# A change to a kernel

A Trainium2 kernel in Tile for eight cores. Each change is traced through the code before it is run; then its result is given, and at the end why.

## The inputs

From the reference program:

~~~python
D_MODEL = 2048
BATCH = 1
SEQ = 512
DEPTH = 1
D_SSM = D_MODEL // 2
D_ATT = D_MODEL - D_SSM
SSM_HEADDIM = 64
SSM_HEADS = D_SSM // SSM_HEADDIM
SSM_GROUPS = 2
SSM_HPG = SSM_HEADS // SSM_GROUPS
SSM_STATE = 128
CONV_WIDTH = 4
CHUNK = 128
D_CONV = D_SSM + 2 * SSM_GROUPS * SSM_STATE
ATT_HEADDIM = 64
ATT_HEADS = D_ATT // ATT_HEADDIM
ATT_KV_HEADS = 2
ATT_QPK = ATT_HEADS // ATT_KV_HEADS
WINDOW = 128
D_KV = ATT_KV_HEADS * ATT_HEADDIM
PEER_HEADS = 8
PEER_KEYS = 128
PEER_EXPERTS = PEER_KEYS * PEER_KEYS
PEER_TOPK = 16
PEER_QDIM = 256
PEER_HALF = PEER_QDIM // 2
PEER_TOKEN_BLOCK = 128
N_MOD = 6
ALPHA = (2.0 * DEPTH) ** 0.25
BETA = (8.0 * DEPTH) ** -0.25
EPS = 1e-5
SPLIT_IDX = (D_SSM,
             D_SSM + D_CONV,
             D_SSM + D_CONV + SSM_HEADS,
             D_SSM + D_CONV + SSM_HEADS + D_ATT,
             D_SSM + D_CONV + SSM_HEADS + D_ATT + D_KV)
D_IN = SPLIT_IDX[-1] + D_KV
kernel_name = "hybrid_ssd_swa_peer_deepnorm_adaln"
~~~

The reference program's inputs, by name, type and shape, before any split over the cores:

~~~text
x: bfloat16 [1, 512, 2048]
c: bfloat16 [1, 2048]
w_ada: bfloat16 [1, 2048, 12288]
b_ada: bfloat16 [1, 12288]
w_in: bfloat16 [1, 2048, 3856]
conv_w: bfloat16 [1, 4, 1536]
conv_b: bfloat16 [1, 1536]
dt_bias: bfloat16 [1, 16]
a_log: bfloat16 [1, 16]
d_skip: bfloat16 [1, 16]
ssm_norm_g: bfloat16 [1, 1024]
attn_sinks: bfloat16 [1, 16]
attn_norm_g: bfloat16 [1, 1024]
w_out: bfloat16 [1, 2048, 2048]
ln1_g: bfloat16 [1, 2048]
ln1_b: bfloat16 [1, 2048]
peer_w_q: bfloat16 [1, 2048, 2048]
peer_sub_keys: bfloat16 [1, 8, 2, 128, 128]
peer_u: bfloat16 [1, 16384, 2048]
peer_v: bfloat16 [1, 16384, 2048]
ln2_g: bfloat16 [1, 2048]
ln2_b: bfloat16 [1, 2048]
~~~

## The kernel

This version passes the check below. Parts that the changes do not touch are left out, as marked.

~~~python
from concourse import mybir
import concourse.bass as bass
from concourse.masks import make_identity
BF = mybir.dt.bfloat16
F32 = mybir.dt.float32
U32 = mybir.dt.uint32
A = mybir.AluOpType
AF = mybir.ActivationFunctionType
AX = mybir.AxisListType
PSUM = bass.MemoryType.PSUM
GROUPS = [list(range(8))]
ALPHA = 2.0 ** 0.25
EPS = 1e-5
NEG = -1.0e30
ds = bass.ds
def input_shard_spec():
    every = ("core_a", "core_b", "hbm")
    return {
        "peer_u": (None, every, None),
        "peer_v": (None, every, None),
        "peer_w_q": (None, None, every),
        "peer_sub_keys": (None, every, None, None, None),
    }
def kernel(tc, ins, outs):
# ... lines 25 to 27 left out
    V, S, T, PO = nc.vector, nc.scalar, nc.tensor, nc.gpsimd
    out = outs[0][0]
    def exchange(dst, src, **kw):
        with tc.collective(replica_groups=GROUPS, shared_outs=[dst], sems=1) as cc:
            (sem,) = cc.sems
            inc = cc.remote_dma_broadcast_einops(dst, src, remote_sem=sem, **kw)
            cc.wait_inc(sem, inc, acquire=[dst])
    from contextlib import ExitStack
    root = ExitStack()
    with root:
        const = root.enter_context(tc.tile_pool(name="const", bufs=1))
        big = root.enter_context(tc.tile_pool(name="big", bufs=1))
        wst = root.enter_context(tc.tile_pool(name="wst", bufs=3))
        pmm = root.enter_context(tc.tile_pool(name="pmm", bufs=3, space=PSUM))
        ptp = root.enter_context(tc.tile_pool(name="ptp", bufs=1, space=PSUM))
        put = root.enter_context(tc.tile_pool(name="put", bufs=2, space=PSUM))
        psm = root.enter_context(tc.tile_pool(name="psm", bufs=2, space=PSUM))
        def mm():
            return pmm.tile([128, 512], F32, name="mm", tag="mm")
        def tp():
            return ptp.tile([128, 1024], BF, name="tp", tag="tp")
        def ut():
            return put.tile([128, 1024], BF, name="ut", tag="ut")
        def sm():
            return psm.tile([128, 512], F32, name="sm", tag="sm")
        bulk = []
        def load2(dst, src):
            for k in (0, 8):
                load(dst[:, k:k + 8], src[:, k:k + 8])
        def load(dst, src, depth=2):
            d = nc.sync.dma_start(out=dst, in_=src)
            if len(bulk) >= depth:
                tc.add_manual_dep(d.ins, bulk[-depth].ins.name, mybir.DependencyInfo(mybir.DependencyClass.Sync, mybir.DependencyReason.DATA), reason="few loads in flight")
            bulk.append(d)
        c_sb = const.tile([128, 16], BF, name="c_sb")
        nc.sync.dma_start(out=c_sb[:], in_=ins["c"][0].rearrange("(p k) -> p k", k=16))
        wada = ins["w_ada"][0].rearrange("(p k) n -> p k n", k=16)
        def load_wada(j):
            t = wst.tile([128, 16, 256], BF, name="wa", tag="wa")
            load2(t[:], wada[:, :, ds(pid * 256 + j * 2048, 256)])
            return t
        brow = const.tile([32, 128], BF, name="brow")
        S.dma_start(out=brow[:], in_=ins["b_ada"][0, 0:4096].rearrange("(a b) -> a b", b=128))
        vrow = const.tile([76, 128], BF, name="vrow")
        S.dma_start(out=vrow[0:48, :], in_=ins["conv_w"][0].rearrange("w (b f) -> (w b) f", f=128))
        S.dma_start(out=vrow[48:60, :], in_=ins["conv_b"][0].rearrange("(b f) -> b f", f=128))
        S.dma_start(out=vrow[60:68, :], in_=ins["ssm_norm_g"][0].rearrange("(b f) -> b f", f=128))
        S.dma_start(out=vrow[68:76, :], in_=ins["attn_norm_g"][0].rearrange("(b f) -> b f", f=128))
        wa = [load_wada(0)]
        rows8 = const.tile([8, 8, 256], BF, name="rows8")
# ... lines 78 to 82 left out
        xp = [big.tile([128, 2, 2048], BF, name=f"xp{h}", tag=f"xp{h}") for h in range(2)]
# ... lines 84 to 86 left out
        wi = [big.tile([128, 16, 128], BF, name=f"wi{j}", tag=f"wi{j}") for j in range(4)]
        OZ, OX, OSH, OD, OQ = 0, 1024, 2048, 2560, 2576
# ... lines 89 to 92 left out
        wdt = const.tile([128, 16, 2], BF, name="wdt")
        nc.sync.dma_start(out=wdt[:], in_=win[:, :, ds(pid * 2 + OD, 2)])
        head2 = const.tile([128, 3, 2], BF, name="head2")
        for j, n in enumerate(("dt_bias", "a_log", "attn_sinks")):
            nc.sync.dma_start(out=head2[:, j, :], in_=ins[n][:, ds(pid * 2, 2)].to_broadcast([128, 2]))
        dsk = const.tile([128, 1], BF, name="dsk")
# ... lines 99 to 101 left out
        uT = [big.tile([128, 16, 128], BF, name=f"uT{e}", tag=f"u{e}") for e in range(16)]
        u_in = ins["peer_u"][0]
        def load_u(*es):
            for e in es:
                load(uT[e][:].rearrange("p k e -> p (k e)"), u_in[e * 128:(e + 1) * 128, :])
        ident = const.tile([128, 128], BF, name="ident")
        make_identity(nc, ident[:])
        tri = const.tile([128, 128], F32, name="tri")
        PO.memset(tri[:], 1.0)
        PO.affine_select(out=tri[:], in_=tri[:], pattern=[[1, 128]], compare_op=A.is_ge, fill=0.0, base=0, channel_multiplier=-1)
        cmask = const.tile([128, 128], BF, name="cmask")
        PO.memset(cmask[:], 0.0)
        PO.affine_select(out=cmask[:], in_=cmask[:], pattern=[[1, 128]], compare_op=A.is_ge, fill=NEG, base=0, channel_multiplier=-1)
        band = const.tile([128, 256], BF, name="band")
        PO.memset(band[:], 0.0)
        PO.affine_select(out=band[:, 0:128], in_=band[:, 0:128], pattern=[[1, 128]], compare_op=A.is_gt, fill=NEG, base=0, channel_multiplier=-1)
        PO.affine_select(out=band[:, 128:256], in_=band[:, 128:256], pattern=[[-1, 128]], compare_op=A.is_ge, fill=NEG, base=0, channel_multiplier=1)
        exp8 = const.tile([8, 128], BF, name="exp8")
        PO.memset(exp8[:], 1.0)
        PO.affine_select(out=exp8[:], in_=exp8[:], pattern=[[1, 128]], compare_op=A.is_ge, fill=0.0, base=0, channel_multiplier=-16)
        PO.affine_select(out=exp8[:], in_=exp8[:], pattern=[[-1, 128]], compare_op=A.is_ge, fill=0.0, base=15, channel_multiplier=16)
        q16 = const.tile([128, 16], F32, name="q16")
        V.tensor_reduce(out=q16[:], in_=ident[:].rearrange("p (r q) -> p q r", q=16), axis=AX.X, op=A.add)
        zfold = const.tile([128, 240], BF, name="zfold")
        V.memset(zfold[:], 0.0)
        V.tensor_copy(out=zfold[:, 112:128], in_=q16[:])
        bsum = const.tile([128, 8, 16], F32, name="bsum")
        V.tensor_scalar(out=bsum[:], in0=q16[:].unsqueeze(1).to_broadcast([128, 8, 16]), scalar1=1.0 / 2048, scalar2=None, op0=A.mult)
        ones = const.tile([128, 1], BF, name="ones")
        V.memset(ones[:], 1.0)
        epsc = const.tile([128, 1], F32, name="epsc")
        V.memset(epsc[:], EPS)
        onesf = const.tile([128, 128], F32, name="onesf")
        V.memset(onesf[:], 1.0)
        onesq = const.tile([128, 128], BF, name="onesq")
        V.memset(onesq[:], 1.0)
        negs = const.tile([128, 128], BF, name="negs")
        V.memset(negs[:], NEG)
        nbsum = const.tile([128, 128], F32, name="nbsum")
        V.tensor_scalar(out=nbsum[:], in0=bsum[:].rearrange("p a b -> p (a b)"), scalar1=-1.0, scalar2=None, op0=A.mult)
        mhalf = const.tile([128, 8], F32, name="mhalf")
        V.memset(mhalf[:], -0.5)
        x_own = const.tile([128, 4, 256], BF, name="x_own")
        lnv = const.tile([128, 4, 256], F32, name="lnv")
        modr = const.tile([128, 4, 256], F32, name="modr")
        keysT = const.tile([128, 2, 128], BF, name="keysT")
        u1s = const.tile([128, 4, 256], F32, name="u1s")
        rn = const.tile([128, 4, 4], F32, name="rn")
        front = ExitStack()
        mid = root.enter_context(tc.tile_pool(name="mid", bufs=1))
        midt = root.enter_context(tc.tile_pool(name="midt", bufs=2))
        fp = front.enter_context(tc.tile_pool(name="front", bufs=1))
        ft = front.enter_context(tc.tile_pool(name="ftmp", bufs=2))
        kraw = fp.tile([128, 2, 128], BF, name="kraw")
# ... lines 156 to 160 left out
        wo = wst.tile([128, 2, 2048], BF, name="wo", tag="wa")
        for j in (4, 5):
            t = big.tile([128, 16, 256], BF, name="wax", tag=f"xp{j - 4}")
# ... lines 164 to 172 left out
        selk = fp.tile([128, 2, 64], BF, name="selk")
        for h in range(2):
            V.tensor_copy(out=selk[:, h, :], in_=ident[:, ds(grp * 64, 64)])
        def proj(j):
            p = mm()
            for k in range(16):
                T.matmul(p[:], lhsT=wi[j][:, k, :], rhs=hT[:, k, :], start=(k == 0), stop=(k == 15))
            return p
        pre = [fp.tile([128, 515], BF, name=f"pre{j}", tag=f"pre{j}") for j in range(3)]
        for j in range(3):
            PO.memset(pre[j][:, 0:3], 0.0)
        diagw = fp.tile([128, 12, 128], BF, name="diagw")
        def make_diag(j):
            for w in range(4 * j, 4 * j + 4):
                V.tensor_scalar(out=diagw[:, w, :], in0=ident[:], scalar1=cols[:, w:w + 1], scalar2=None, op0=A.mult)
        conv = {}
        def do_conv(j, nm):
            p2 = mm()
            for w in range(4):
                T.matmul(p2[:], lhsT=diagw[:, 4 * j + w, :], rhs=pre[j][:, w:w + 512], start=(w == 0), stop=(w == 3))
            t = fp.tile([128, 512], BF, name=f"cv{nm}")
            S.activation(out=t[:], in_=p2[:], func=AF.Silu, bias=cols[:, 12 + j:13 + j])
            conv[nm] = t
        def run(*gens):
            gens = list(gens)
            while gens:
                for g in list(gens):
                    if next(g, "end") == "end":
                        gens.remove(g)
        def take(g, n):
            for _ in range(n):
                next(g, None)
                yield
        fill_on = ["v", "s"]
        def u_filler():
            for e in range(16):
                for b in range(2):
                    pt = ut()
                    for k in range(8):
                        T.transpose(pt[:, k * 128:k * 128 + 128], uT[e][:, b * 8 + k, :], ident[:])
                    o = uT[e][:, b * 8:b * 8 + 8, :].rearrange("p k e -> p (k e)")
                    if fill_on[(2 * e + b) % len(fill_on)] == "v":
                        V.tensor_copy(out=o, in_=pt[:])
                    else:
                        S.copy(out=o, in_=pt[:])
                    yield
        def warm(n):
            p = mm()
            for _ in range(n):
                T.matmul(p[:], lhsT=ident[:], rhs=wo[:, 0, 0:512], start=True, stop=True)
        def expand_rows():
            for j in range(4):
                p = ptp.tile([128, 512], F32, name="tpf", tag="tp") if j == 0 else mm()
                T.matmul(p[:, 0:256], lhsT=exp8[:], rhs=rows8[:, j, :], start=True, stop=True)
                T.matmul(p[:, 256:512], lhsT=exp8[:], rhs=rows8[:, 4 + j, :], start=True, stop=True)
                V.tensor_copy(out=lnv[:, j, :], in_=p[:, 0:256])
                V.tensor_copy(out=modr[:, j, :], in_=p[:, 256:512])
        def mods():
            m2c = fp.tile([128, 8], F32, name="m2c")
            mhl = fp.tile([128, 2, 8], BF, name="mhl")
            for part in range(2):
                pc2 = put.tile([128, 512], F32, name="utf", tag="ut")
                for c in range(4):
                    j, h = 2 + 2 * part + c // 2, c % 2
                    for k in range(16):
                        T.matmul(pc2[:, c:c + 1], lhsT=wa[j][:, k, h * 128:h * 128 + 128], rhs=sc[:, k:k + 1], start=(k == 0), stop=(k == 15))
                V.tensor_copy(out=m2c[:, 4 * part:4 * part + 4], in_=pc2[:, 0:4])
                yield
            V.tensor_copy(out=mhl[:, 0], in_=m2c[:])
            V.tensor_tensor(out=mhl[:, 1], in0=m2c[:], in1=mhl[:, 0], op=A.subtract)
            mod2 = big.tile([16, 4, 256], F32, name="mod2", tag="wi2")
            for b in range(2):
                p = sm()
                for c in range(4):
                    for w in range(2):
                        T.matmul(p[0:16, c * 128:c * 128 + 128], lhsT=mhl[:, w, 4 * b + c:4 * b + c + 1].to_broadcast([128, 16]), rhs=ident[:], start=(w == 0), stop=(w == 1))
                S.copy(out=mod2[:, 2 * b:2 * b + 2, :].rearrange("p j f -> p (j f)"), in_=p[0:16, :])
                yield
            pt = tp()
            for c in range(2):
                T.transpose(pt[:, c * 128:c * 128 + 128], kraw[:, c, :], ident[:])
            V.tensor_copy(out=keysT[:].rearrange("p c n -> p (c n)"), in_=pt[:, 0:256])
            modx = big.tile([128, 4, 256], F32, name="modx", tag="recv")
            exchange(modx[:], mod2[:], repeat="R q j f -> S (R q) j f")
            yield
            for j in range(4):
                V.tensor_tensor(out=modr[:, j], in0=modr[:, j], in1=modx[:, j], op=A.add)
            V.scalar_tensor_tensor(out=G2[:], in0=modr[:, 2, :], scalar=1.0, in1=lnv[:, 0, :], op0=A.add, op1=A.mult)
            V.scalar_tensor_tensor(out=B2[:], in0=modr[:, 2, :], scalar=1.0, in1=lnv[:, 1, :], op0=A.add, op1=A.mult)
            V.tensor_tensor(out=B2[:], in0=B2[:], in1=modr[:, 1, :], op=A.add)
            V.tensor_scalar(out=lnv[:, 0:2, :], in0=lnv[:, 0:2, :], scalar1=ALPHA, scalar2=None, op0=A.mult)
        G2 = const.tile([128, 256], F32, name="G2")
        B2 = const.tile([128, 256], F32, name="B2")
        zs = fp.tile([128, 512], F32, name="zs")
        yg = mid.tile([128, 2, 512], BF, name="yg")
        sq = fp.tile([128, 2, 512], BF, name="sq")
        dtb = fp.tile([128, 4, 2], F32, name="dtb")
        zc = fp.tile([128, 1], F32, name="zc")
        edec = big.tile([128, 2, 8, 128], BF, name="edec", tag="wi0")
        st = {}
        ebc, dec = edec[:, 0], edec[:, 1]
        def small(name, n):
            return fp.tile([128, n], F32, name=name)
        def ssm_dt():
# ... lines 277 to 279 left out
            V.tensor_scalar(out=absx[:, 8:10], in0=head2[:, 1, :], scalar1=-1.0, scalar2=None, op0=A.mult)
            S.activation(out=ex[:], in_=absx[:], func=AF.Exp, scale=-1.0, bias=zc[:])
            S.activation(out=lx[:], in_=ex[:, 0:8], func=AF.Ln, bias=1.0)
            dt = fp.tile([128, 4, 2], F32, name="dt")
            av = fp.tile([128, 4, 2], F32, name="av")
            st.update(dt=dt, av8=av[:].rearrange("p c h -> p (c h)"))
            yield
            V.scalar_tensor_tensor(out=dt[:].rearrange("p c h -> p (c h)"), in0=dt8, scalar=0.0, in1=lx[:], op0=A.max, op1=A.add)
            V.scalar_tensor_tensor(out=av[:], in0=dt[:], scalar=-1.0, in1=ex[:, 8:10].unsqueeze(1).to_broadcast([128, 4, 2]), op0=A.mult, op1=A.mult)
            st["pac"] = pac = sm()
            T.matmul(pac[:, 0:8], lhsT=tri[:], rhs=st["av8"], start=True, stop=True)
            T.matmul(pac[:, 8:16], lhsT=onesf[:], rhs=st["av8"], start=True, stop=True)
            yield
            acum, nacum = small("acum", 16), small("nacum", 8)
            dte, dtx = small("dte", 8), small("dtx", 16)
            st.update(nacum=nacum, dtx=dtx)
            V.tensor_copy(out=acum[:], in_=pac[:, 0:16])
            V.tensor_tensor(out=dte[:], in0=acum[:, 8:16], in1=acum[:, 0:8], op=A.subtract)
            S.activation(out=dtx[:, 8:16], in_=acum[:, 8:16], func=AF.Exp)
            S.activation(out=dtx[:, 0:8], in_=dte[:], func=AF.Exp)
            V.tensor_scalar(out=nacum[:], in0=acum[:, 0:8], scalar1=-1.0, scalar2=None, op0=A.mult)
        def ssm_tokens():
            st["pt"] = pt = tp()
            for c in range(4):
                T.transpose(pt[:, c * 128:c * 128 + 128], conv["xs"][:, c * 128:c * 128 + 128], ident[:])
                T.transpose(pt[:, 512 + c * 128:512 + c * 128 + 128], conv["B"][:, c * 128:c * 128 + 128], ident[:])
        def ssm_tokens_out():
            st["Btok"] = fp.tile([128, 4, 128], BF, name="Btok", tag="shr")
            V.tensor_copy(out=st["Btok"][:].rearrange("p c n -> p (c n)"), in_=st["pt"][:, 512:1024])
            st["xdt"] = fp.tile([128, 8, 64], BF, name="xdt")
            V.tensor_tensor(out=st["xdt"][:], in0=st["pt"][:, 0:512].rearrange("p (a f) -> p a f", f=64), in1=st["dt"][:].rearrange("p c h -> p (c h)").unsqueeze(2).to_broadcast([128, 8, 64]), op=A.mult)
        def ssm_decay(half):
            av8 = st["av8"]
            pb, pm = mm(), sm()
            pbv = pb[:].rearrange("p (a l) -> p a l", a=4)
            pmv = pm[:].rearrange("p (a l) -> p a l", a=4)
            for b in range(4):
                ch = half * 4 + b
                T.matmul(pbv[:, b, :], lhsT=av8[:, ch:ch + 1].to_broadcast([128, 128]), rhs=tri[:], start=True, stop=True)
            for b in range(4):
                ch = half * 4 + b
                T.matmul(pmv[:, b, :], lhsT=av8[:, ch:ch + 1].to_broadcast([128, 128]), rhs=tri[:], start=True, stop=False)
                T.matmul(pmv[:, b, :], lhsT=ident[:], rhs=cmask[:], start=False, stop=True)
            yield
            S.activation(out=ebc[:, half * 4:half * 4 + 4, :], in_=pbv[:, :, :], func=AF.Exp)
            for b in range(4):
                ch = half * 4 + b
                S.activation(out=dec[:, ch, :], in_=pmv[:, b, :], func=AF.Exp, bias=st["nacum"][:, ch:ch + 1])
        def ssm_cb():
            st["pcb"] = pcb = put.tile([128, 512], F32, name="utf", tag="ut")
            for c in range(4):
                T.matmul(pcb[:, c * 128:c * 128 + 128], lhsT=conv["B"][:, c * 128:c * 128 + 128], rhs=conv["C"][:, c * 128:c * 128 + 128], start=True, stop=True)
        def ssm_states():
            xde = fp.tile([128, 8, 64], BF, name="xde", tag="pre0")
            V.tensor_tensor(out=xde[:], in0=st["xdt"][:], in1=st["dtx"][:, 0:8].unsqueeze(2).to_broadcast([128, 8, 64]), op=A.mult)
            st["pst"] = pst = ptp.tile([128, 512], F32, name="tpf", tag="tp")
            for c in range(3):
                T.matmul(pst[:, c * 128:c * 128 + 128], lhsT=st["Btok"][:, c, :], rhs=xde[:, 2 * c:2 * c + 2, :].rearrange("p h f -> p (h f)"), start=True, stop=True)
        def by_head(t, h):
            return t.rearrange("p (c h) l -> p h c l", h=2)[:, h]
        def ssm_scale(t, src):
            for h in range(2):
                V.tensor_tensor(out=by_head(t, h), in0=by_head(t, h), in1=src[:].rearrange("p (c l) -> p c l", c=4), op=A.mult)
        def ssm_scan():
            hst = fp.tile([128, 3, 128], F32, name="hst")
            st["prevb"] = prevb = fp.tile([128, 3, 128], BF, name="prevb")
            pst, eend = st["pst"], st["dtx"][:, 8:16]
            V.tensor_copy(out=hst[:, 0, :], in_=pst[:, 0:128])
            for c in range(1, 3):
                for h in range(2):
                    V.scalar_tensor_tensor(out=hst[:, c, h * 64:h * 64 + 64], in0=hst[:, c - 1, h * 64:h * 64 + 64], scalar=eend[:, 2 * c + h:2 * c + h + 1], in1=pst[:, c * 128 + h * 64:c * 128 + h * 64 + 64], op0=A.mult, op1=A.add)
            V.tensor_copy(out=prevb[:], in_=hst[:])
        def ssm_y():
            st["py"] = py = mm()
            for c in range(4):
                for h in range(2):
                    o = py[h * 64:h * 64 + 64, c * 128:c * 128 + 128]
                    T.matmul(o, lhsT=st["xdt"][:, 2 * c + h, :], rhs=dec[:, 2 * c + h, :], start=True, stop=(c == 0))
                    if c:
                        T.matmul(o, lhsT=st["prevb"][:, c - 1, h * 64:h * 64 + 64], rhs=ebc[:, 2 * c + h, :], start=False, stop=True)
        def ssm_out():
            st["y2"] = y2 = fp.tile([128, 512], F32, name="y2")
            V.scalar_tensor_tensor(out=y2[:], in0=conv["xs"][:], scalar=st["dskf"][:], in1=st["py"][:], op0=A.mult, op1=A.add)
            V.tensor_tensor(out=y2[:], in0=y2[:], in1=zs[:], op=A.mult)
            V.tensor_scalar(out=yg[:, 0, :], in0=y2[:], scalar1=cols[:, 15:16], scalar2=None, op0=A.mult)
        pexp = big.tile([128, 8, 256], BF, name="pexp", tag="wi1")
        den, es, rden, sink = small("den", 8), small("es", 8), small("rden", 8), small("sink", 2)
        nm8 = fp.tile([128, 2, 4], F32, name="nm8")
        def att_scores(np_):
            ps = [mm(), mm()]
            pv2 = [p[:].rearrange("p (n s) -> p n s", n=2) for p in ps]
            for nn in range(2):
                n = 2 * np_ + nn
                lo = 128 if n == 0 else 0
                k0 = 0 if n == 0 else (n - 1) * 128
                for h in range(2):
                    T.matmul(pv2[h][:, nn, lo:256], lhsT=qT[h * 64:h * 64 + 64, n * 128:n * 128 + 128], rhs=kT[h * 64:h * 64 + 64, k0:n * 128 + 128], start=True, stop=False)
                for h in range(2):
                    T.matmul(pv2[h][:, nn, lo:256], lhsT=ident[:], rhs=band[:, lo:256], start=False, stop=True)
                    if n == 0:
                        T.matmul(pv2[h][:, nn, 0:128], lhsT=ident[:], rhs=negs[:], start=True, stop=True)
            yield
            for h in range(2):
                mx = ft.tile([128, 2], F32, name="mx", tag="mx")
                V.tensor_reduce(out=mx[:], in_=pv2[h], axis=AX.X, op=A.max)
                V.tensor_scalar(out=nm8[:, h, 2 * np_:2 * np_ + 2], in0=mx[:], scalar1=sink[:, h:h + 1], scalar2=-1.0, op0=A.max, op1=A.mult)
            yield
            for h in range(2):
                for nn in range(2):
                    n = 2 * np_ + nn
                    S.activation(out=pexp[:, 2 * n + h, :], in_=pv2[h][:, nn, :], func=AF.Exp, bias=nm8[:, h, n:n + 1], accum_out=den[:, 2 * n + h:2 * n + h + 1])
        def att_den():
            V.tensor_tensor(out=es[:].rearrange("p (n h) -> p n h", h=2), in0=nm8[:].rearrange("p h n -> p n h"), in1=sink[:].unsqueeze(1).to_broadcast([128, 4, 2]), op=A.add)
            S.activation(out=es[:], in_=es[:], func=AF.Exp)
            yield
            V.tensor_tensor(out=den[:], in0=den[:], in1=es[:], op=A.add)
            V.reciprocal(out=rden[:], in_=den[:])
        def att_diag():
            st["dg"] = dg = diagw[:, 0:8, :]
            for b in (0, 4):
                V.tensor_tensor(out=dg[:, b:b + 4], in0=ident[:].unsqueeze(1).to_broadcast([128, 4, 128]), in1=rden[:, b:b + 4].unsqueeze(2).to_broadcast([128, 4, 128]), op=A.mult)
        def att_values(n, po):
            pt = ptp.tile([128, 512], F32, name="tpf", tag="tp") if n % 2 == 0 else sm()
            ptv = pt[:].rearrange("p (h s t) -> p h s t", h=2, s=2)
            s0 = 1 if n == 0 else 0
            for h in range(2):
                for s in range(s0, 2):
                    T.matmul(ptv[:, h, s, :], lhsT=pexp[:, 2 * n + h, s * 128:s * 128 + 128], rhs=st["dg"][:, 2 * n + h, :], start=True, stop=True)
            yield
            pT = ft.tile([128, 2, 2, 128], BF, name="pT", tag="pT")
            S.copy(out=pT[:, :, s0:2, :], in_=ptv[:, :, s0:2, :])
            yield
            for h in range(2):
                for s in range(s0, 2):
                    T.matmul(po[h * 64:h * 64 + 64, n * 128:n * 128 + 128], lhsT=vtok[:, n - 1 + s, :], rhs=pT[:, h, s, :], start=(s == s0), stop=(s == 1))
        def att_out(po):
            S.activation(out=sq[:, 0, :], in_=st["y2"][:], func=AF.Square)
            S.activation(out=sq[:, 1, :], in_=po[:], func=AF.Square)
            V.tensor_scalar(out=yg[:, 1, :], in0=po[:], scalar1=cols[:, 16:17], scalar2=None, op0=A.mult)
        wq = wst.tile([128, 16, 256], BF, name="wq", tag="wa")
        load2(wq[:], ins["peer_w_q"][0].rearrange("(k p) n -> p k n", p=128))
        manual = {mybir.EngineType.PE, mybir.EngineType.DVE, mybir.EngineType.Activation}
        fill = u_filler()
        with tc.manual_schedule(engines=manual):
            sc = const.tile([128, 16], BF, name="sc")
            S.activation(out=sc[:], in_=c_sb[:], func=AF.Silu)
            pc = sm()
            for j in range(2):
                for h in range(2):
                    for k in range(16):
                        T.matmul(pc[:, 2 * j + h:2 * j + h + 1], lhsT=wa[j][:, k, h * 128:h * 128 + 128], rhs=sc[:, k:k + 1], start=(k == 0), stop=(k == 15))
            m1 = fp.tile([128, 4], F32, name="m1")
            V.tensor_copy(out=m1[:], in_=pc[:, 0:4])
            m1all = fp.tile([128, 8, 4], F32, name="m1all")
            exchange(m1all[:], m1[:], repeat="R p f -> S p R f")
            pt = tp()
            T.transpose(pt[:, 0:32], brow[:], ident[0:32, 0:32])
            bcol = fp.tile([128, 32], F32, name="bcol")
            V.tensor_copy(out=bcol[:], in_=pt[:, 0:32])
            mcol = fp.tile([128, 2, 16], F32, name="mcol")
            V.tensor_tensor(out=mcol[:].rearrange("p j (r h) -> p j r h", h=2), in0=m1all[:].rearrange("p r (j h) -> p j r h", h=2), in1=bcol[:].rearrange("p (j r h) -> p j r h", j=2, h=2), op=A.add)
            V.tensor_scalar(out=mcol[:, 1, :], in0=mcol[:, 1, :], scalar1=1.0, scalar2=None, op0=A.add)
            hT = big.tile([128, 16, 512], BF, name="hT", tag="hT")
            xbanks = [(put, "ut"), (put, "ut"), (pmm, "mm"), (pmm, "mm"), (psm, "sm"), (psm, "sm"), (ptp, "tp"), (pmm, "mm")]
            for tpair in range(2):
                for k4 in range(4):
                    pool, tag = xbanks[4 * tpair + k4]
                    pt = pool.tile([128, 1024], BF, name="xt", tag=tag)
                    for b in range(4):
                        for i in range(2):
                            T.transpose(pt[:, b * 256 + i * 128:b * 256 + i * 128 + 128], xp[tpair][:, i, (4 * k4 + b) * 128:(4 * k4 + b + 1) * 128], ident[:])
                    for b in range(4):
                        kk = 4 * k4 + b
                        o, src = hT[:, kk, tpair * 256:tpair * 256 + 256], pt[:, b * 256:b * 256 + 256]
                        if (4 * tpair + k4) in (0, 2, 4, 5, 7):
                            V.tensor_scalar(out=o, in0=src, scalar1=mcol[:, 1, kk:kk + 1], scalar2=mcol[:, 0, kk:kk + 1], op0=A.mult, op1=A.add)
                        else:
                            S.activation(out=o, in_=src, func=AF.Identity, scale=mcol[:, 1, kk:kk + 1], bias=mcol[:, 0, kk:kk + 1])
            p = mm()
            for t in range(2):
                for k in range(16):
                    T.matmul(p[:, t * 256:t * 256 + 256], lhsT=wi[0][:, k, :], rhs=hT[:, k, t * 256:t * 256 + 256], start=(k == 0), stop=(k == 15))
            shr = fp.tile([128, 512], BF, name="shr", tag="shr")
            V.tensor_copy(out=shr[:], in_=p[:])
            recv = big.tile([128, 8, 512], BF, name="recv", tag="recv")
            exchange(recv[:], shr[:], repeat="R p f -> S p R f")
            pt = tp()
            T.transpose(pt[:, 0:76], vrow[:], ident[0:76, 0:76])
            vcol = fp.tile([128, 76], F32, name="vcol")
            V.tensor_copy(out=vcol[:], in_=pt[:, 0:76])
            cols = mid.tile([128, 17], F32, name="cols")
            taps = vcol[:, 0:48].rearrange("p (w b) -> p w b", b=12)
            for j, off in ((0, pid), (1, grp + 8), (2, grp + 10)):
                V.tensor_copy(out=cols[:, 4 * j:4 * j + 4].unsqueeze(2), in_=taps[:, :, ds(off, 1)])
                V.tensor_copy(out=cols[:, 12 + j:13 + j], in_=vcol[:, ds(off + 48, 1)])
            V.tensor_copy(out=cols[:, 15:16], in_=vcol[:, ds(pid + 60, 1)])
# ... lines 476 to 478 left out
            S.copy(out=pre[0][:, 3:515], in_=p[:])
            pd = sm()
            for i in range(4):
                for k in range(16):
                    T.matmul(pd[:, i * 2:i * 2 + 2], lhsT=hT[:, k, i * 128:i * 128 + 128], rhs=wdt[:, k, :], start=(k == 0), stop=(k == 15))
            V.tensor_tensor(out=dtb[:], in0=pd[:, 0:8].rearrange("p (i f) -> p i f", f=2), in1=head2[:, 0:1, :].to_broadcast([128, 4, 2]), op=A.add)
            make_diag(1)
            make_diag(2)
            do_conv(0, "xs")
            pz = proj(2)
            S.activation(out=zs[:], in_=pz[:], func=AF.Silu)
            V.tensor_copy(out=pre[1][:, 3:515].unsqueeze(1), in_=recv[:, ds(grp, 1), :])
            V.tensor_copy(out=pre[2][:, 3:515].unsqueeze(1), in_=recv[:, ds(grp + 2, 1), :])
            do_conv(1, "B")
            do_conv(2, "C")
            S.preload_act_table_set("natural_log_exp_and_others")
            V.tensor_scalar(out=zc[:], in0=conv["C"][:, 0:1], scalar1=0.0, scalar2=None, op0=A.mult)
            p = mm()
            T.matmul(p[:], lhsT=selk[:].rearrange("p a b -> p (a b)"), rhs=recv[:, 4, :], start=True, stop=True)
            kT = fp.tile([128, 512], BF, name="kT")
            V.tensor_copy(out=kT[:], in_=p[:])
            p = sm()
            for i in range(4):
                T.matmul(p[:, i * 64:i * 64 + 64], lhsT=recv[:, 5, i * 128:i * 128 + 128], rhs=selk[:, 0, :], start=True, stop=True)
            vtok = fp.tile([128, 4, 64], BF, name="vtok")
            V.tensor_copy(out=vtok[:].rearrange("p i f -> p (i f)"), in_=p[:, 0:256])
            st["dskf"] = small("dskf", 1)
            V.tensor_copy(out=st["dskf"][:], in_=dsk[:])
            V.tensor_scalar(out=sink[:], in0=head2[:, 2, :], scalar1=zc[:], scalar2=None, op0=A.add)
            gdt = ssm_dt()
            next(gdt)
            ssm_tokens()
            h0, h1 = ssm_decay(0), ssm_decay(1)
            s0, s1 = att_scores(0), att_scores(1)
            modg = mods()
            pq = mm()
            for k in range(8):
                T.matmul(pq[:], lhsT=wi[3][:, k, :], rhs=hT[:, k, :], start=(k == 0), stop=False)
            next(gdt)
            next(h0)
            next(h1)
            run(gdt)
            run(h0)
            run(h1)
            ssm_tokens_out()
            for k in range(8, 16):
                T.matmul(pq[:], lhsT=wi[3][:, k, :], rhs=hT[:, k, :], start=False, stop=(k == 15))
            qT = fp.tile([128, 512], BF, name="qT")
            V.tensor_scalar(out=qT[:], in0=pq[:], scalar1=0.125, scalar2=None, op0=A.mult)
            next(s0)
            ssm_states()
            ssm_cb()
            next(s0)
            next(s1)
            run(s0)
            ssm_scan()
            next(s1)
            next(modg)
            ssm_scale(dec, st["pcb"])
            ssm_scale(ebc, conv["C"])
            run(s1)
            ssm_y()
            gden = att_den()
            next(gden)
            run(gden)
            att_diag()
            fill_on[:] = ["s"]
            run(take(fill, 2))
            ssm_out()
            po = mm()
            v = [att_values(n, po) for n in range(4)]
            next(v[0])
            next(v[0])
            next(v[1])
            next(v[1])
            run(v[0])
            next(v[2])
            next(v[2])
            run(v[1])
            next(v[3])
            next(v[3])
            run(v[2])
            run(v[3])
            att_out(po)
            pss = sm()
            for a in range(2):
                for i in range(4):
                    T.matmul(pss[:, a * 4 + i:a * 4 + i + 1], lhsT=sq[:, a, i * 128:i * 128 + 128], rhs=ones[:], start=True, stop=True)
            ssq = mid.tile([128, 8], F32, name="ssq")
            V.tensor_copy(out=ssq[:], in_=pss[:, 0:8])
            ssall = mid.tile([128, 8, 8], F32, name="ssall")
            exchange(ssall[:], ssq[:], repeat="R p f -> S p R f")
            fill_on[:] = ["s"]
            next(modg)
            expand_rows()
            next(modg)
            next(modg)
            next(modg)
            run(take(fill, 1))
            warm(4)
            sst = mid.tile([128, 8], F32, name="sst")
            V.tensor_reduce(out=sst[:], in_=ssall[:].rearrange("p r v -> p v r"), axis=AX.X, op=A.add)
            rr = mid.tile([128, 8], F32, name="rr")
            S.activation(out=rr[:], in_=sst[:], func=AF.Ln, scale=1.0 / 1024, bias=epsc[:])
            S.activation(out=rr[:], in_=rr[:], func=AF.Exp, scale=-0.5)
            rdg = big.tile([128, 2, 2, 2, 128], BF, name="rdg", tag="wi1")
            rrv = rr[:].rearrange("p (a h i) -> p h a i", a=2, h=2)
            for hf in range(2):
                for a in range(2):
                    V.tensor_tensor(out=rdg[:, hf, a], in0=ident[:].unsqueeze(1).to_broadcast([128, 2, 128]), in1=rrv[:, hf, a].unsqueeze(2).to_broadcast([128, 2, 128]), op=A.mult)
                p = sm()
                T.matmul(p[:], lhsT=onesq[:], rhs=rdg[:, hf].rearrange("p a i t -> p (a i t)"), start=True, stop=True)
                ygv = yg[:, :, hf * 256:hf * 256 + 256]
                V.tensor_tensor(out=ygv, in0=ygv, in1=p[:].rearrange("p (a t) -> p a t", a=2), op=A.mult)
        front.close()
        back = ExitStack()
        bp = back.enter_context(tc.tile_pool(name="back", bufs=1))
        bt = back.enter_context(tc.tile_pool(name="btmp", bufs=2))
        iotaN = bp.tile([128, 128, 16], BF, name="iotaN")
        iota16 = bp.tile([128, 16, 16], BF, name="iota16")
        pows = []
        def fold(p, src, dcs=range(8)):
            for dc in dcs:
                T.matmul(p[:, 0:256], lhsT=zfold[:, 112 - 16 * dc:240 - 16 * dc], rhs=src[:, dc * 256:dc * 256 + 256], start=(dc == 0), stop=(dc == 7))
        def moments(pool, u, stat, rn, tag, on_act=False):
            junk = pool.tile([128, 256], BF, name="junk" + tag, tag="junk" + tag)
            S.activation(out=junk[:], in_=u, func=AF.Square, accum_out=stat[:, 1:2])
            yield
            p = sm()
            T.matmul(p[:, 0:1], lhsT=nbsum[:], rhs=stat[:, 0:1], start=True, stop=True)
            T.matmul(p[:, 1:3], lhsT=bsum[:].rearrange("p a b -> p (a b)"), rhs=stat[:, 0:2], start=True, stop=True)
            V.tensor_copy(out=rn[:, 1:4], in_=p[:, 0:3])
            var = pool.tile([128, 1], F32, name="var" + tag, tag="var" + tag)
            V.scalar_tensor_tensor(out=var[:], in0=rn[:, 2:3], scalar=rn[:, 1:2], in1=rn[:, 3:4], op0=A.mult, op1=A.add)
            V.tensor_scalar(out=var[:], in0=var[:], scalar1=0.0, scalar2=EPS, op0=A.max, op1=A.add)
            if on_act:
                S.activation(out=var[:], in_=var[:], func=AF.Ln)
                pows.append(S.activation(out=rn[:, 0:1], in_=var[:], func=AF.Exp, scale=-0.5))
            else:
                PO.tensor_tensor(out=rn[:, 0:1], in0=var[:], in1=mhalf[:, 0:1], op=A.pow)
        yrp = [big.tile([128, 2, 2048], BF, name=f"yr{hf}", tag=f"xp{hf}") for hf in range(2)]
        h2m = [const.tile([128, 16, 32], BF, name=f"h2m{hf}") for hf in range(2)]
        ysp = big.tile([128, 4, 2048], BF, name="ysp", tag="hT")
        def out_proj(i):
            ys = ysp[:, i]
            for d in range(4):
                p = mm()
                for a in range(2):
                    T.matmul(p[:], lhsT=yg[:, a, i * 128:i * 128 + 128], rhs=wo[:, a, d * 512:d * 512 + 512], start=(a == 0), stop=(a == 1))
                if d % 2 == 0 and i != 2:
                    V.tensor_copy(out=ys[:, d * 512:d * 512 + 512], in_=p[:])
                else:
                    S.copy(out=ys[:, d * 512:d * 512 + 512], in_=p[:])
                if d < 3:
                    yield
        def norm1(i):
            p = tpn()
            fold(p, yrp[i // 2][:, i % 2])
            yield
            g = midt.tile([128, 256], F32, name="g", tag="g")
            V.tensor_tensor(out=g[:], in0=p[:, 0:256], in1=modr[:, 0, :], op=A.mult)
            u1 = u1s[:, i, :]
            stat = midt.tile([128, 2], F32, name="stat", tag="stat")
            V.scalar_tensor_tensor(out=u1, in0=x_own[:, i, :], scalar=ALPHA, in1=g[:], op0=A.mult, op1=A.add, accum_out=stat[:, 0:1])
            for _ in moments(midt, u1, stat, rn[:, i, :], "a", True):
                yield
            hh = midt.tile([128, 256], F32, name="hh", tag="hh")
            V.scalar_tensor_tensor(out=hh[:], in0=u1, scalar=rn[:, i, 1:2], in1=G2[:], op0=A.add, op1=A.mult)
            yield
            hb = midt.tile([128, 256], BF, name="hb", tag="hb")
            V.scalar_tensor_tensor(out=hb[:], in0=hh[:], scalar=rn[:, i, 0:1], in1=B2[:], op0=A.mult, op1=A.add)
            yield
            pt = tp()
            for h in range(2):
                T.transpose(pt[:, h * 128:h * 128 + 128], hb[:, h * 128:h * 128 + 128], ident[:])
            h2v = h2m[i // 2][:].rearrange("p (dc h) (i q) -> p dc h i q", h=2, i=2)
            V.tensor_copy(out=h2v[:, :, :, i % 2, :], in_=pt[:, 0:256].rearrange("p (h dc q) -> p dc h q", h=2, dc=8))
        def tpn():
            return pmm.tile([128, 512], F32, name="mm", tag="mm")
        h2 = big.tile([128, 2, 8, 512], BF, name="h2", tag="hT")
        def share_h2(hf):
            exchange(h2[:, hf], h2m[hf][:].rearrange("p k t -> p (k t)"), repeat="R p f -> S p R f")
        h2k = [h2[:, hf].rearrange("p r (k t) -> p k r t", t=32) for hf in range(2)]
        def query(hf, res):
            qs = bp.tile([128, 2, 2, 8, 16], BF, name=f"qs{hf}")
            res.append(qs)
            p = mm()
            for c in range(2):
                for k in range(16):
                    T.matmul(p[:, c * 256:c * 256 + 256], lhsT=wq[:, k, c * 128:c * 128 + 128], rhs=h2k[hf][:, k], start=(k == 0), stop=(k == 15))
                S.copy(out=qs[:, c].rearrange("p i r q -> p r i q"), in_=p[:, c * 256:c * 256 + 256].rearrange("p (r i q) -> p r i q", r=8, i=2))
                yield
        def scores(hf, qs):
            scs = bt.tile([128, 2, 2, 128], F32, name="scs", tag="scs")
            p = put.tile([128, 512], F32, name="ut", tag="ut")
            for i in range(2):
                for c in range(2):
                    T.matmul(p[:, (2 * i + c) * 128:(2 * i + c) * 128 + 128], lhsT=qs[:, c, i].rearrange("p r q -> p (r q)"), rhs=keysT[:, c, :], start=True, stop=True)
            S.copy(out=scs[:].rearrange("p i c n -> p (i c n)"), in_=p[:])
            return scs
        def routing(scs):
            val = bt.tile([128, 2, 2, 16], F32, name="val", tag="val")
            idx = bt.tile([128, 2, 2, 16], U32, name="idx", tag="idx")
            wrk = bt.tile([128, 2, 2, 128], F32, name="wrk", tag="wrk")
# ... lines 683 to 689 left out
            idf = bt.tile([128, 4, 16], BF, name="idf", tag="idf")
            V.tensor_copy(out=idf[:], in_=idx[:].rearrange("p i c k -> p (i c) k"))
            cand = bt.tile([128, 2, 16, 16], F32, name="cand", tag="scs")
            V.tensor_tensor(out=cand[:], in0=val[:, :, 0, :].unsqueeze(3).to_broadcast([128, 2, 16, 16]), in1=val[:, :, 1, :].unsqueeze(2).to_broadcast([128, 2, 16, 16]), op=A.add)
            best = bt.tile([128, 2, 16], F32, name="best", tag="best")
            pos = bt.tile([128, 2, 16], U32, name="pos", tag="pos")
            cw2 = bt.tile([128, 2, 256], F32, name="cw2", tag="wrk")
# ... lines 697 to 703 left out
            dif = bt.tile([128, 2, 16], F32, name="dif", tag="dif")
            V.tensor_tensor(out=dif[:], in0=best[:], in1=best[:, :, 0:1].to_broadcast([128, 2, 16]), op=A.subtract)
            ab = bt.tile([128, 2, 2, 16], U32, name="ab", tag="ab")
            V.tensor_scalar(out=ab[:, :, 0, :], in0=pos[:], scalar1=4, scalar2=None, op0=A.logical_shift_right)
            V.tensor_scalar(out=ab[:, :, 1, :], in0=pos[:], scalar1=15, scalar2=None, op0=A.bitwise_and)
            abf = bt.tile([128, 4, 16], BF, name="abf", tag="abf")
            V.tensor_copy(out=abf[:], in_=ab[:].rearrange("p i c k -> p (i c) k"))
            pay = bt.tile([128, 2, 3, 16], BF, name="pay", tag="pay")
            eq = bt.tile([128, 4, 16, 16], BF, name="eq", tag="scs")
# ... lines 713 to 718 left out
            ew = bt.tile([128, 2, 16], F32, name="ew", tag="ew")
            S.activation(out=ew[:], in_=dif[:], func=AF.Exp)
            zsum = bt.tile([128, 2], F32, name="zsum", tag="zsum")
# ... lines 722 to 725 left out
        def send_routes(pay):
            pt = tp()
            for v in range(6):
                T.transpose(pt[0:16, v * 128:v * 128 + 128], pay[:, v // 3, v % 3, :], ident[:])
            rs = bt.tile([16, 6, 128], BF, name="rs", tag="rs")
            S.copy(out=rs[:].rearrange("p v t -> p (v t)"), in_=pt[0:16, 0:768])
            rv = bt.tile([128, 6, 16], BF, name="rv", tag="rv")
            exchange(rv[:], rs[:], rearrange="R k v (S q) -> S (R k) v q")
            return rv
        def one_hots(rv):
            res = []
            for i in range(2):
                oab = wst.tile([128, 2, 128, 16], BF, name="oab", tag="wa")
                oa, ob = oab[:, 0], oab[:, 1]
                V.tensor_tensor(out=oa, in0=iotaN[:], in1=rv[:, 3 * i:3 * i + 1, :].to_broadcast([128, 128, 16]), op=A.is_equal)
                V.tensor_tensor(out=ob, in0=iotaN[:], in1=rv[:, 3 * i + 1:3 * i + 2, :].to_broadcast([128, 128, 16]), op=A.is_equal)
                V.tensor_tensor(out=ob, in0=ob, in1=rv[:, 3 * i + 2:3 * i + 3, :].to_broadcast([128, 128, 16]), op=A.mult)
                res.append((oa, ob))
            return res
        GT = [None, None]
        def gates(hf, hots):
            gs = big.tile([128, 2, 128, 16], BF, name="gs", tag="recv")
# ... lines 748 to 759 left out
            gt = big.tile([128, 2, 8, 256], BF, name=f"gt{hf}", tag=f"xp{hf}")
            exchange(gt[:], gs[:].rearrange("p i (s l) q -> p i s (l q)", s=8), rearrange="R j a S f -> S j a R f")
            GT[hf] = gt
        ga = [big.tile([128, 2, 4, 256], BF, name=f"ga{w}", tag=f"wi{w}") for w in range(4)]
        def activations(hf, es):
            for e2 in es:
                p = mm()
                for b in range(2):
                    e = 2 * e2 + b
                    for k in range(16):
                        T.matmul(p[:, b * 256:b * 256 + 256], lhsT=uT[e][:, k, :], rhs=h2k[hf][:, k], start=(k == 0), stop=(k == 15))
                        if k == 7 or (k == 15 and b == 0):
                            yield
                S.activation(out=ga[e2 // 2][:, hf, 2 * (e2 % 2):2 * (e2 % 2) + 2, :], in_=p[:].rearrange("p (b t) -> p b t", b=2), func=AF.Gelu)
                yield
        with tc.manual_schedule(engines=manual):
# ... lines 776 to 786 left out
            n = [norm1(i) for i in range(4)]
            def hop(*ks):
                for k in ks:
                    next(n[k], None)
# ... lines 791 to 812 left out
            tc.add_manual_dep(it.ins, pows[3].ins.name, mybir.DependencyInfo(mybir.DependencyClass.Sync, mybir.DependencyReason.DATA), reason="after the norms")
            it = PO.iota(iota16[:], pattern=[[0, 16], [1, 16]], base=0, channel_multiplier=0, allow_small_or_imprecise_dtypes=True)
            tc.add_manual_dep(it.ins, pows[3].ins.name, mybir.DependencyInfo(mybir.DependencyClass.Sync, mybir.DependencyReason.DATA), reason="after the norms")
            late = len(bulk)
            load_u(12, 13, 14, 15)
            for d in bulk[late:]:
                tc.add_manual_dep(d.ins, pows[3].ins.name, mybir.DependencyInfo(mybir.DependencyClass.Sync, mybir.DependencyReason.DATA), reason="after the exchanges")
# ... lines 820 to 849 left out
        for e in range(16):
            t = big.tile([128, 2048], BF, name=f"v{e}", tag=f"u{e}")
            nc.sync.dma_start(out=t[:], in_=ins["peer_v"][0][e * 128:(e + 1) * 128, :])
            vt.append(t)
        oal = big.tile([128, 4, 2048], BF, name="oal", tag="hT")
        yx2 = big.tile([128, 2, 2048], BF, name="yx2", tag="recv")
        def weights(i):
            hf, il = i // 2, i % 2
            wy = wst.tile([128, 2, 2048], BF, name="wy", tag="wa")
            W = wy[:, 0].rearrange("p (e t) -> p e t", e=16)
            gtv = GT[hf][:, il].rearrange("p r (l q) -> p l r q", q=16)
            for b in range(4):
                gav = ga[b][:, hf].rearrange("p e (r i q) -> p i e r q", r=8, i=2)[:, il]
                V.tensor_tensor(out=W[:, b * 4:b * 4 + 4].rearrange("p e (r q) -> p e r q", r=8), in0=gav, in1=gtv[:, b * 4:b * 4 + 4], op=A.mult)
            return W, wy[:, 1]
        def norm2(i):
# ... lines 866 to 869 left out
            g = bt.tile([128, 256], F32, name="g3", tag="scs")
            V.tensor_tensor(out=g[:], in0=p[:, 0:256], in1=modr[:, 3, :], op=A.mult)
            u2 = bt.tile([128, 256], F32, name="u2", tag="wrk")
            stat = bt.tile([128, 2], F32, name="stat2", tag="stat2")
            V.scalar_tensor_tensor(out=u2[:], in0=g[:], scalar=1.0, in1=u1s[:, i, :], op0=A.mult, op1=A.add, accum_out=stat[:, 0:1])
            rb = bt.tile([128, 4], F32, name="rb", tag="rb")
# ... lines 876 to 878 left out
            ob2 = bt.tile([128, 256], BF, name="ob2", tag="ob2")
# ... lines 880 to 909 left out
~~~

## The check

Each version is built for the chip and then run in the instruction-level simulator with its race detector on. The run must end, and the outputs must be finite and agree with the reference within bounds. A version can fail by a data race, a semaphore race, a deadlock, NaN or inf, wrong values, a read of memory that it has not written, or a refusal by the build. The simulator fills memory that was never written with NaN and refuses most reads of bytes that still belong to an earlier tile. Tile gives a tile its slot at its first write; tiles of one tag take their slots in the order in which the code first writes them, while other ready work may be reordered; a deadlock over slots is found when the kernel is built. The race detector takes semaphore waits and drains, with what follows from them, as order. Queue order serves between TensorE's matmuls and transposes, except in the row-tile case below; on another engine it does not order a compute instruction's write after an earlier compute instruction's read, whatever the distance. It also counts as data races, when nothing orders them, two engines on one PSUM bank and 32-partition quadrant, reads included; two matmuls from different row tiles of one tiling mode into one bank and quadrant; and two Pool instructions in which different Q7 cores both read or both write the same 16 partitions, the cores being counted from each operand's start partition. A wait on an engine's compute instruction covers its earlier compute instructions. Most reads of SBUF or PSUM bytes last written under another tensor's name are refused, padding included.

## Change 1, to the kernel above

~~~diff
--- before.py
+++ after.py
@@ -237,9 +237,10 @@
                     for k in range(16):
                         T.matmul(pc2[:, c:c + 1], lhsT=wa[j][:, k, h * 128:h * 128 + 128], rhs=sc[:, k:k + 1], start=(k == 0), stop=(k == 15))
                 V.tensor_copy(out=m2c[:, 4 * part:4 * part + 4], in_=pc2[:, 0:4])
+                if part == 1:
+                    V.tensor_copy(out=mhl[:, 0], in_=m2c[:])
+                    V.tensor_tensor(out=mhl[:, 1], in0=m2c[:], in1=mhl[:, 0], op=A.subtract)
                 yield
-            V.tensor_copy(out=mhl[:, 0], in_=m2c[:])
-            V.tensor_tensor(out=mhl[:, 1], in0=m2c[:], in1=mhl[:, 0], op=A.subtract)
             mod2 = big.tile([16, 4, 256], F32, name="mod2", tag="wi2")
             for b in range(2):
                 p = sm()
@@ -310,21 +311,17 @@
             V.tensor_tensor(out=st["xdt"][:], in0=st["pt"][:, 0:512].rearrange("p (a f) -> p a f", f=64), in1=st["dt"][:].rearrange("p c h -> p (c h)").unsqueeze(2).to_broadcast([128, 8, 64]), op=A.mult)
         def ssm_decay(half):
             av8 = st["av8"]
-            pb, pm = mm(), sm()
+            pb = mm()
             pbv = pb[:].rearrange("p (a l) -> p a l", a=4)
-            pmv = pm[:].rearrange("p (a l) -> p a l", a=4)
             for b in range(4):
                 ch = half * 4 + b
                 T.matmul(pbv[:, b, :], lhsT=av8[:, ch:ch + 1].to_broadcast([128, 128]), rhs=tri[:], start=True, stop=True)
+            yield
+            S.activation(out=ebc[:, half * 4:half * 4 + 4, :], in_=pbv[:, :, :], func=AF.Exp)
+            T.matmul(pbv[:, :, :], lhsT=ident[:], rhs=cmask[:].unsqueeze(1).to_broadcast([128, 4, 128]), start=False, stop=True, skip_group_check=True)
             for b in range(4):
                 ch = half * 4 + b
-                T.matmul(pmv[:, b, :], lhsT=av8[:, ch:ch + 1].to_broadcast([128, 128]), rhs=tri[:], start=True, stop=False)
-                T.matmul(pmv[:, b, :], lhsT=ident[:], rhs=cmask[:], start=False, stop=True)
-            yield
-            S.activation(out=ebc[:, half * 4:half * 4 + 4, :], in_=pbv[:, :, :], func=AF.Exp)
-            for b in range(4):
-                ch = half * 4 + b
-                S.activation(out=dec[:, ch, :], in_=pmv[:, b, :], func=AF.Exp, bias=st["nacum"][:, ch:ch + 1])
+                S.activation(out=dec[:, ch, :], in_=pbv[:, b, :], func=AF.Exp, bias=st["nacum"][:, ch:ch + 1])
         def ssm_cb():
             st["pcb"] = pcb = put.tile([128, 512], F32, name="utf", tag="ut")
             for c in range(4):
@@ -512,17 +509,20 @@
             s0, s1 = att_scores(0), att_scores(1)
             modg = mods()
             pq = mm()
-            for k in range(8):
-                T.matmul(pq[:], lhsT=wi[3][:, k, :], rhs=hT[:, k, :], start=(k == 0), stop=False)
+            def qproj(ks):
+                for k in ks:
+                    T.matmul(pq[:], lhsT=wi[3][:, k, :], rhs=hT[:, k, :], start=(k == 0), stop=(k == 15))
+            qproj(range(8))
             next(gdt)
             next(h0)
+            run(gdt)
+            qproj(range(8, 11))
+            run(h0)
             next(h1)
-            run(gdt)
-            run(h0)
+            qproj(range(11, 14))
             run(h1)
             ssm_tokens_out()
-            for k in range(8, 16):
-                T.matmul(pq[:], lhsT=wi[3][:, k, :], rhs=hT[:, k, :], start=False, stop=(k == 15))
+            qproj(range(14, 16))
             qT = fp.tile([128, 512], BF, name="qT")
             V.tensor_scalar(out=qT[:], in0=pq[:], scalar1=0.125, scalar2=None, op0=A.mult)
             next(s0)
@@ -543,8 +543,9 @@
             run(gden)
             att_diag()
             fill_on[:] = ["s"]
-            run(take(fill, 2))
             ssm_out()
+            next(modg)
+            run(take(fill, 1))
             po = mm()
             v = [att_values(n, po) for n in range(4)]
             next(v[0])
@@ -569,7 +570,6 @@
             ssall = mid.tile([128, 8, 8], F32, name="ssall")
             exchange(ssall[:], ssq[:], repeat="R p f -> S p R f")
             fill_on[:] = ["s"]
-            next(modg)
             expand_rows()
             next(modg)
             next(modg)
~~~

### Trace

1. Hunks in order.
 - `mods`: the two `mhl` writes move from after the part loop into trip `part == 1`, before its `yield`. Buffers `m2c`, `mhl`.
 - `ssm_decay`: the `sm` tile `pm` is dropped. The bank `pb` (tag "mm") now carries the unmasked values for `ebc`, and then, after one 512-column `cmask` matmul with `start=False`, the masked values for `dec`.
 - Scheduling of pq: `qproj` splits k into 0-7, 8-10, 11-13, 14-15. `run(gdt)` and `run(h0)` move ahead of `next(h1)`.
 - After `att_diag`: `take(fill, 2)` becomes `next(modg)` plus `take(fill, 1)`, following `ssm_out()`.
 - After the `ssall` exchange: one `next(modg)` is removed.

2. `mods` writes. Part 0 fills `m2c[:, 0:4]`, part 1 fills `m2c[:, 4:8]`. `mhl[:, 0]` is then copied from all 8 columns and `mhl[:, 1]` is the remainder. In trip part=1 both halves are written before the copy, by the line above it. The DVE read-after-write is the same pair as before and Tile supplies the wait. Closed.

3. Count of `modg` steps. Yields are: part 0, part 1, b=0, b=1, exchange, so 5. Before: one after `next(s1)`, one after the `ssall` exchange, three after `expand_rows`, so 5. After: one, one before `po`, three, so 5. The core-to-core exchange stays at the same step, after the `ssall` exchange. Are `wa[4]` and `wa[5]` ready for part 1? PE waits only for their loads into tags xp0 and xp1, whose former readers are the x transposes, long issued. No cycle arises from that.

4. Tag "ut", 2 slots. First writes in code order: `pcb`, `pc2` part 0, `pc2` part 1, then the fill tile. `pcb` is read by `ssm_scale(dec, st["pcb"])`, issued on DVE before part 1 is issued on PE; `pc2` part 0 is released by its copy to `m2c`. Each waits only on earlier work. Does the shorter filler leave `uT` untransposed? The printed takes fall from 3 to 2, and the lines that drain the remaining units are left out, so this stays undecided.

5. `qproj`. k=0 gives start=True, k=15 gives stop=True, and the ranges cover 0..15 once each. The matmuls in between target other tiles, and two live tiles do not share a bank, so no other `first_mm` lands in pq's bank. `qT` reads after k=15. Closed.

6. "mm", 3 slots: pq, pb of h0, pb of h1. `run(h0)` queues the mask matmul on PE behind ACT's exp into `ebc`; that exp needs only h0's first four matmuls. `nacum` comes from `run(gdt)`, issued before. `next(s0)` then takes two "mm" slots, freed by the `dec` reads and the `qT` read, all issued earlier. No cycle. "sm" only loses users.

7. Ordering in `pb`: PE writes, ACT reads for `ebc`, PE writes the mask, ACT reads for `dec`. These are dependencies on one tile, tracked by Tile, which serialises same-bank pairs of two engines. No bank conflict follows.

8. Operand legality: lhsT is `ident` [128,128] bf16, rhs is `cmask` broadcast to [128,4,128], bf16, 512 columns, one bank of fp32. `skip_group_check=True` turns off the group check for this matmul. The step-0 broadcast is a read, in dim 1 and not in the partition dim. Nothing here to refuse.

9. Does that matmul add, or overwrite? Run h0 by hand.
 - b=0: `start=True` on columns 0-127, all 128 partitions. The Trainium skill's PSUM page says a `first_mm` matmul clears the written-bits of the whole 2 KiB bank in the quadrants it writes, then sets its own columns. Bits set: 0-127.
 - b=1: `start=True` clears the bank's bits again, sets 128-255. Data of 0-127 stay, bits clear.
 - b=2: bits set only for 256-383.
 - b=3: bits set only for 384-511.
 - The exp into `ebc` reads data, which are right in all four blocks. ACT does not change the bits.
 - The mask matmul has `start=False`: columns 384-511 accumulate; columns 0-383 have clear bits, so they are overwritten with `cmask` alone, 0 or -1e30.

10. Was the old code exposed? It issued, for each b, `start=True` and at once `start=False` on the same columns, so the bit was still set when the mask came. The new order separates them by later `start=True` matmuls in the same bank. So h0 loses channels 0, 1, 2, and h1 loses 4, 5, 6, on every schedule, since PE order is fixed.

11. Size of the error. `dec[:, ch, :]` becomes exp(0 + nacum) where unmasked, instead of exp(acum_l - acum_s). `av` is -dt·exp(a_log), so acum falls along the chunk and nacum = -acum is positive and grows over 128 tokens. With dt·exp(a_log) at 0.7 per token, nacum reaches about 90 and fp32 exp passes its top near 88.7, giving inf in `dec`. With about 0.35, it reaches 45, `dec` is near 3e19, and `Square` of `y2` in `att_out` goes past 3.4e38.

12. Onward: `dec` inf times `pcb` of either sign enters `ssm_y`, where sums of opposite infinities give NaN. Alternatively inf in `sq` reaches `ssq`, and through the exchange `sst` on every core. For small dt·exp(a_log) in every head the result stays finite but wrong. The input values of `dt_bias` and `a_log` are not given, so the split between the two rests on magnitudes; 16 heads give many chances for the larger case.

13. Weighing. The lost accumulation in `ssm_decay` is certain under the bank-wide clearing rule. No race, deadlock or refusal was found ahead of it. Positive exponents summed over 128 tokens make overflow the likelier first sign, with finite wrong values next. The forecast is a failure by non-finite values arising from `dec`.

Verdict before the run: it produces NaN or inf (chance of passing: 8 in 100).

### Result

The version produced NaN or inf.

~~~text
concourse.bass_interp.WorkerFailure: Worker process crashed during simulation: 5 (exit code 1), 7 (exit code 1)
Worker 5 raised bass_rust.NonfiniteError: dt.float32@mm_737_set+256:[[512, 128], [1, 128]]_acted has 55 nonfinite elements, 0.335693359375%
(The other workers' errors are in this exception's `raised`, and on stderr.)
~~~

## Trying a fix

Step 9 found it. On workers 5 and 7, offset 256 of `mm_737_set` is block b=2 of a `pb` bank; 55 of 16384 exponentials are nonfinite. Only the first block's matmul may clear bits; the others then overwrite and set theirs, so the mask adds everywhere, without a second bank.

~~~diff
--- before.py
+++ after.py
@@ -316,5 +316,5 @@
             for b in range(4):
                 ch = half * 4 + b
-                T.matmul(pbv[:, b, :], lhsT=av8[:, ch:ch + 1].to_broadcast([128, 128]), rhs=tri[:], start=True, stop=True)
+                T.matmul(pbv[:, b, :], lhsT=av8[:, ch:ch + 1].to_broadcast([128, 128]), rhs=tri[:], start=(b == 0), stop=True, skip_group_check=True)
             yield
             S.activation(out=ebc[:, half * 4:half * 4 + 4, :], in_=pbv[:, :, :], func=AF.Exp)
~~~

Block 0 clears the bank's bits; blocks 1 to 3 write disjoint columns whose bits are clear, so they overwrite. All 512 columns then carry set bits, and the `cmask` matmul adds to each. Slot counts and the order of engines stay as they were. The remaining risk is a fault hidden behind the first one, such as the two filler steps instead of three if the left-out lines drain a fixed number. Chance of passing: 85 in 100.

The patched version passed the check.

The pass confirms that one clearing per bank lets the mask add in all four blocks: a cure that keeps the whole change, with its one bank per half and its single mask matmul. The patched version was not run on a chip. The cause puts the element count "On workers 5 and 7"; that line is worker 5's, and worker 7's own message is not shown. No other printed place shows this slip.

## Why change 1 failed

The rule is on the Trainium skill's PSUM page: a `start=True` matmul clears the written-bits of its whole 2 KiB bank in the quadrants it writes, leaving the data; a `start=False` matmul adds where a bit is set and overwrites where it is clear. The old kernel masked each block right after its own `start=True`. The page measured this clearing on trn2, so a chip would overwrite the same blocks too (not run).

The trace in hindsight. The forecast was right, and steps 9 and 10 decided it. The reported block is among those that step 9 named. The result settles the doubt of steps 11 and 12 over inputs: the exp itself overflowed on worker 5, before any product or sum. The 55 elements equal 10+9+...+1, the unmasked triangle of partitions 118 to 127, likely those whose `nacum` passes about 88.7, as step 11 estimated. Step 4's open point about fewer filler steps rested on left-out lines; the patched version takes the same two and passed, so they did no harm.

To carry over. A `start=False` matmul overwrites a block whose written-bits a later `start=True` matmul in the same bank and quadrants has cleared and no matmul has set again since; where the bits are set, it adds.
